# FFN up-projection reworked as a seven-product block multiplication, with the down projection in two groups and SBUF pools rebalanced

A Trainium2 kernel in Tile, reviewed for correctness before it was run.

## The reference

~~~python
import jax, jax.numpy as jnp
from jax import lax
import numpy as np
D_MODEL = 1024
BATCH = 1
SEQ = 512
DEPTH = 2
SB_HEADS = 4
SB_HEAD_DIM = 64
Q_BLOCK = 128
RET_HEADS = 4
RET_QK_DIM = 64
RET_V_DIM = 128
RET_CHUNK = 128
ROPE_BASE = 10000.0
POOL_GROUPS = 4
POOL_GROUP_DIM = 64
POOL_WINDOWS = (2, 4, 8, 16)
N_BRANCHES = 3
D_FF = 2816
EPS = 1e-6
SB_W = SB_HEADS * SB_HEAD_DIM
RET_QK_W = RET_HEADS * RET_QK_DIM
RET_V_W = RET_HEADS * RET_V_DIM
POOL_W = POOL_GROUPS * POOL_GROUP_DIM
SPLITS = (SB_W, SB_W, SB_W, RET_QK_W, RET_QK_W, RET_V_W, RET_V_W, POOL_W, N_BRANCHES * D_MODEL)
D_IN = SB_W * 3 + RET_QK_W * 2 + RET_V_W * 2 + POOL_W + N_BRANCHES * D_MODEL
kernel_name = "hybrid_sb_retention_pool_macaron"
def rmsnorm(x, g):
    xf = x.astype(jnp.float32)
    y = xf * lax.rsqrt(jnp.mean(xf * xf, axis=-1, keepdims=True) + EPS)
    return (y * g.astype(jnp.float32)).astype(x.dtype)
def swiglu_half(h, w1, w3, w2):
    return 0.5 * ((jax.nn.silu(h @ w1) * (h @ w3)) @ w2)
def stick_breaking_attention(q, k, v):
    B, S, H, dh = q.shape
    qf = (q.astype(jnp.float32) * (dh ** -0.5)).transpose(0, 2, 1, 3)
    kf = k.astype(jnp.float32).transpose(0, 2, 1, 3)
    vf = v.astype(jnp.float32).transpose(0, 2, 1, 3)
    nb = S // Q_BLOCK
    q_blocks = qf.reshape(B, H, nb, Q_BLOCK, dh).transpose(2, 0, 1, 3, 4)
    key_pos = jnp.arange(S)
    def block(args):
        qb, start = args
        z = jnp.einsum('bhqd,bhkd->bhqk', qb, kf)
        q_pos = start + jnp.arange(Q_BLOCK)
        mask = key_pos[None, :] < q_pos[:, None]
        log_beta = jax.nn.log_sigmoid(z)
        log_fail = jnp.where(mask, log_beta - z, 0.0)
        after = lax.cumsum(log_fail, axis=3, reverse=True) - log_fail
        w = jnp.where(mask, jnp.exp(log_beta + after), 0.0)
        return jnp.einsum('bhqk,bhkd->bhqd', w, vf)
    out = lax.map(block, (q_blocks, jnp.arange(nb) * Q_BLOCK))
    return out.transpose(1, 0, 3, 2, 4).reshape(B, S, H * dh)
def rotary(x, cos, sin):
    half = x.shape[-1] // 2
    x1, x2 = x[..., :half], x[..., half:]
    c = cos[None, :, None, :]
    s = sin[None, :, None, :]
    return jnp.concatenate([x1 * c - x2 * s, x2 * c + x1 * s], axis=-1)
def retention(q, k, v, g):
    B, S, H, dk = q.shape
    dv = v.shape[-1]
    half = dk // 2
    pos = jnp.arange(S, dtype=jnp.float32)
    inv_freq = ROPE_BASE ** (-jnp.arange(half, dtype=jnp.float32) / half)
    ang = pos[:, None] * inv_freq[None, :]
    cos, sin = jnp.cos(ang), jnp.sin(ang)
    qf = rotary(q.astype(jnp.float32), cos, sin)
    kf = rotary(k.astype(jnp.float32), cos, sin) * (dk ** -0.5)
    vf = v.astype(jnp.float32)
    log_gamma = jnp.log(1.0 - 2.0 ** (-5.0 - jnp.arange(H, dtype=jnp.float32)))
    C = RET_CHUNK
    N = S // C
    qc = qf.reshape(B, N, C, H, dk)
    kc = kf.reshape(B, N, C, H, dk)
    vc = vf.reshape(B, N, C, H, dv)
    idx = jnp.arange(C, dtype=jnp.float32)
    diff = idx[:, None] - idx[None, :]
    causal = diff >= 0
    decay = jnp.where(causal[None], jnp.exp(jnp.where(causal, diff, 0.0)[None] * log_gamma[:, None, None]), 0.0)
    scores = jnp.einsum('bnihd,bnjhd->bnhij', qc, kc) * decay
    intra = jnp.einsum('bnhij,bnjhe->bnihe', scores, vc)
    k_decay = jnp.exp((C - 1 - idx)[:, None] * log_gamma[None, :])
    kv = jnp.einsum('bnjhd,bnjhe->nbhde', kc * k_decay[:, :, None], vc)
    chunk_decay = jnp.exp(C * log_gamma)[None, :, None, None]
    def step(state, kv_n):
        return chunk_decay * state + kv_n, state
    _, states = lax.scan(step, jnp.zeros((B, H, dk, dv), jnp.float32), kv)
    q_decay = jnp.exp((idx + 1)[:, None] * log_gamma[None, :])
    cross = jnp.einsum('bnihd,nbhde->bnihe', qc * q_decay[:, :, None], states)
    y = (intra + cross).reshape(B, S, H, dv)
    y = y * lax.rsqrt(jnp.mean(y * y, axis=-1, keepdims=True) + EPS)
    return y.reshape(B, S, H * dv) * jax.nn.silu(g.astype(jnp.float32))
def pool_mixer(u, w_pool, pool_scale):
    B, S, _ = u.shape
    uf = u.astype(jnp.float32).reshape(B, S, POOL_GROUPS, POOL_GROUP_DIM)
    cs = jnp.concatenate([jnp.zeros((B, 1, POOL_GROUPS, POOL_GROUP_DIM), jnp.float32),
                          jnp.cumsum(uf, axis=1)], axis=1)
    t = jnp.arange(S)
    win = jnp.array(POOL_WINDOWS)
    lo = jnp.maximum(t[:, None] + 1 - win[None, :], 0)
    count = (t[:, None] + 1 - lo).astype(jnp.float32)
    cs_lo = cs[:, lo, jnp.arange(POOL_GROUPS)[None, :], :]
    mean = (cs[:, 1:] - cs_lo) / count[None, :, :, None]
    y = jnp.einsum('bsgc,gce->bsge', mean - uf, w_pool.astype(jnp.float32))
    return y.reshape(B, S, POOL_W) * pool_scale.astype(jnp.float32)
def setup_inputs(seed: int = 0) -> dict:
    key = jax.random.key(seed)
    ks = jax.random.split(key, 20)
    def w(k, shape, fan_in):
        return jax.random.normal(k, shape, jnp.float32) * (fan_in ** -0.5)
    def gain(k, shape):
        return 1.0 + 0.02 * jax.random.normal(k, shape, jnp.float32)
    return {
        "x": jax.random.normal(ks[0], (BATCH, SEQ, D_MODEL), jnp.float32),
        "g_ffn1": gain(ks[1], (DEPTH, D_MODEL)),
        "w1_ffn1": w(ks[2], (DEPTH, D_MODEL, D_FF), D_MODEL),
        "w3_ffn1": w(ks[3], (DEPTH, D_MODEL, D_FF), D_MODEL),
        "w2_ffn1": w(ks[4], (DEPTH, D_FF, D_MODEL), D_FF),
        "g_mix": gain(ks[5], (DEPTH, D_MODEL)),
        "w_in": w(ks[6], (DEPTH, D_MODEL, D_IN), D_MODEL),
        "w_branch_sb": w(ks[7], (DEPTH, SB_W, D_MODEL), SB_W),
        "w_branch_ret": w(ks[8], (DEPTH, RET_V_W, D_MODEL), RET_V_W),
        "w_branch_pool": w(ks[9], (DEPTH, POOL_W, D_MODEL), POOL_W),
        "w_pool": w(ks[10], (DEPTH, POOL_GROUPS, POOL_GROUP_DIM, POOL_GROUP_DIM), POOL_GROUP_DIM),
        "pool_scale": gain(ks[11], (DEPTH, POOL_W)),
        "w_out": w(ks[12], (DEPTH, D_MODEL, D_MODEL), D_MODEL),
        "g_ffn2": gain(ks[13], (DEPTH, D_MODEL)),
        "w1_ffn2": w(ks[14], (DEPTH, D_MODEL, D_FF), D_MODEL),
        "w3_ffn2": w(ks[15], (DEPTH, D_MODEL, D_FF), D_MODEL),
        "w2_ffn2": w(ks[16], (DEPTH, D_FF, D_MODEL), D_FF),
        "g_final": gain(ks[17], (D_MODEL,)),
    }
def reference(x, g_ffn1, w1_ffn1, w3_ffn1, w2_ffn1, g_mix, w_in, w_branch_sb, w_branch_ret,
              w_branch_pool, w_pool, pool_scale, w_out, g_ffn2, w1_ffn2, w3_ffn2, w2_ffn2, g_final):
    B, S, D = x.shape
    split_points = [int(p) for p in np.cumsum(SPLITS)[:-1]]
    for l in range(DEPTH):
        x = x + swiglu_half(rmsnorm(x, g_ffn1[l]), w1_ffn1[l], w3_ffn1[l], w2_ffn1[l])
        h = rmsnorm(x, g_mix[l])
        proj = h @ w_in[l]
        q_sb, k_sb, v_sb, q_r, k_r, v_r, g_r, u_p, gate = jnp.split(proj, split_points, axis=-1)
        y_sb = stick_breaking_attention(q_sb.reshape(B, S, SB_HEADS, SB_HEAD_DIM),
                                        k_sb.reshape(B, S, SB_HEADS, SB_HEAD_DIM),
                                        v_sb.reshape(B, S, SB_HEADS, SB_HEAD_DIM))
        y_ret = retention(q_r.reshape(B, S, RET_HEADS, RET_QK_DIM),
                          k_r.reshape(B, S, RET_HEADS, RET_QK_DIM),
                          v_r.reshape(B, S, RET_HEADS, RET_V_DIM), g_r)
        y_pool = pool_mixer(u_p, w_pool[l], pool_scale[l])
        gates = jax.nn.sigmoid(gate.astype(jnp.float32)).reshape(B, S, N_BRANCHES, D)
        merged = (gates[:, :, 0] * (y_sb @ w_branch_sb[l].astype(jnp.float32))
                  + gates[:, :, 1] * (y_ret @ w_branch_ret[l].astype(jnp.float32))
                  + gates[:, :, 2] * (y_pool @ w_branch_pool[l].astype(jnp.float32)))
        x = x + merged.astype(x.dtype) @ w_out[l]
        x = x + swiglu_half(rmsnorm(x, g_ffn2[l]), w1_ffn2[l], w3_ffn2[l], w2_ffn2[l])
    return rmsnorm(x, g_final)
_drawn_inputs = setup_inputs
def setup_inputs(seed=0):
    import zlib
    import numpy as np
    out = dict(_drawn_inputs(seed))
    spreads = {}
    factors = {'g_ffn1': 4.123, 'pool_scale': 20.561, 'g_ffn2': 30.424, 'g_final': 23.808, 'g_mix': 3.659}
    for name, (base, spread) in spreads.items():
        noise = np.random.default_rng([zlib.crc32(name.encode()), seed]).standard_normal(out[name].shape)
        drawn = base * np.exp(spread * noise) if base else spread * noise
        out[name] = __import__('jax').numpy.asarray(drawn.astype(out[name].dtype))
    for name, factor in factors.items():
        out[name] = (out[name] * factor).astype(out[name].dtype)
    return out
~~~

## The kernel before

This version passed the check below.

~~~python
from contextlib import ExitStack
import numpy as np
import concourse.bass as bass
import concourse.tile as tile
from concourse import mybir
from concourse._compat import with_exitstack
F32 = mybir.dt.float32
F32R = mybir.dt.float32r
AF = mybir.ActivationFunctionType
ALU = mybir.AluOpType
PSUM = bass.MemoryType.PSUM
P = 128
D = 1024
S = 512
L = 2
DFF = 2816
EPS = 1e-6
KD = D // P
KF = DFF // P
NB = S // P
HD = 64
NH = 4
WINDOWS = (2, 4, 8, 16)
W2_PIECES = (8, 8, 6)
N_TABLES = 6
class Trunk:
    def __init__(self, ctx, tc, a):
        self.nc, self.tc, self.a = tc.nc, tc, a
        pool = lambda name, bufs, **k: ctx.enter_context(tc.tile_pool(name=name, bufs=bufs, **k))
        self.const = pool("const", 1)
        self.whi = pool("whi", 3)
        self.wlo = pool("wlo", 3)
        self.raw = pool("raw", 4)
        self.big = pool("big", 27)
        self.sc = pool("sc", 8)
        self.nrm = pool("nrm", 1)
        self.ps = pool("ps", 8, space=PSUM)
        self.n = 0
    def nm(self, s):
        self.n += 1
        return f"{s}_{self.n}"
    def sb(self, pool, dt=F32, w=S):
        return pool.tile([P, w], dt, tag=pool.name, name=self.nm(pool.name))
    def pair(self, dt=F32):
        return self.big.tile([P, 2, S], dt, tag="big", name=self.nm("big"))
    def acc(self, tag="ps"):
        return self.ps.tile([P, S], F32, tag=tag, bufs={"ps": 3, "po": 1}[tag], name=self.nm(tag))
    def acc2(self):
        return self.ps.tile([P, 2, S], F32, tag="mx", bufs=2, name=self.nm("mx"))
    def unit(self, src, n):
        nc = self.nc
        if self.ready:
            out, self.ready = self.ready, None
            return out
        hi = self.whi.tile([P, 8 * P], F32R, tag="whi", name=self.nm("whi"))
        lo = self.wlo.tile([P, 8 * P], F32R, tag="wlo", name=self.nm("wlo"))
        raw = self.raw.tile([P, 8 * P], F32, tag="raw", name=self.nm("raw"))
        nc.sync.dma_start(raw[:, :n], src)
        self.split(hi[:, :n], lo[:, :n], raw[:, :n])
        return hi, lo
    def split(self, hi, lo, src):
        self.nc.scalar.copy(hi, src)
        self.nc.vector.tensor_sub(lo, src, hi.bitcast(F32))
    def parts(self, src):
        t, n = self.pair(F32R), src.shape[1]
        self.split(t[:, 0, :n], t[:, 1, :n], src)
        return t[:, 0, :n], t[:, 1, :n]
    def mm3(self, out, w, x, first, last):
        mm = self.nc.tensor.matmul
        mm(out, w[0], x[0], start=first, stop=False)
        mm(out, w[0], x[1], start=False, stop=False)
        mm(out, w[1], x[0], start=False, stop=last)
    def pin(self, instruction):
        self.tc.keep_in_program_order(instruction)
    def table_set(self, name):
        self.pin(self.nc.scalar.preload_act_table_set(name))
    def setup(self):
        nc, a, c = self.nc, self.a, self.const
        self.table_set("silu_and_others")
        self.x = c.tile([P, KD, S], F32, name="x")
        self.xh = c.tile([P, KD, S], F32R, name="xh")
        self.xl = c.tile([P, KD, S], F32R, name="xl")
        self.gains = c.tile([P, 7, KD], F32, name="gains")
        nc.scalar.dma_start(self.gains[:], a["gains"])
        self.ready = self.start()
        self.ones = c.tile([P, P], F32, name="ones")
        nc.vector.memset(self.ones[:], 1.0)
        self.ones_r = c.tile([P, P], F32R, name="ones_r")
        nc.vector.tensor_copy(self.ones_r[:], self.ones[:])
        self.eps = c.tile([P, 1], F32, name="eps")
        nc.vector.memset(self.eps[:], EPS)
    def constants(self):
        nc, a, c = self.nc, self.a, self.const
        self.pscale = c.tile([P, L, 2], F32, name="pscale")
        self.misc = c.tile([P, 2, 17], F32, name="misc")
        t = self.sb(self.sc)
        for dst, src in ((self.pscale[:], "pscale"), (self.misc[:], "misc"), (t[:, :P], "ntri")):
            self.pin(nc.scalar.dma_start(dst, a[src]))
        nc.vector.memset(t[:, P : 2 * P], -1.0)
        self.ntri = c.tile([P, P], F32R, name="ntri")
        nc.vector.tensor_copy(self.ntri[:], t[:, :P])
        self.nones = c.tile([P, P], F32R, name="nones")
        nc.vector.tensor_copy(self.nones[:], t[:, P : 2 * P])
    def start(self):
        nc, a = self.nc, self.a
        raw = self.raw.tile([P, 8 * P], F32, tag="raw", name=self.nm("raw"))
        hi = self.whi.tile([P, 8 * P], F32R, tag="whi", name=self.nm("whi"))
        lo = self.wlo.tile([P, 8 * P], F32R, tag="wlo", name=self.nm("wlo"))
        cuts, step = (0, 2, 8), (1, 2)
        for i in range(2):
            w = slice(cuts[i] * P, cuts[i + 1] * P)
            nc.sync.dma_start(raw[:, w], a["w1_ffn1"][0, 0][:, w])
            for k in range(cuts[i], cuts[i + 1], step[i]):
                ks = slice(k, k + step[i])
                nc.sync.dma_start(self.x[:, ks], a["xT"][ks].rearrange("k p s -> p k s"))
        for k in range(0, KD, 2):
            w = slice(k * P, (k + 2) * P)
            self.split(hi[:, w], lo[:, w], raw[:, w])
            for j in (k, k + 1):
                self.scale_gain(j, 0)
        return hi, lo
    def square(self, j):
        nc = self.nc
        if j == 0:
            self.sumsq = self.nrm.tile([P, S], F32, tag="sumsq", name=self.nm("sumsq"))
            self.pin(nc.scalar.activation(self.sumsq[:], self.x[:, 0], AF.Square))
        else:
            sq = self.sb(self.sc)
            self.pin(nc.scalar.activation(sq[:], self.x[:, j], AF.Square))
            nc.vector.tensor_add(self.sumsq[:], self.sumsq[:], sq[:])
    def scale_gain(self, j, i):
        nc = self.nc
        g = self.gains[:, i, j : j + 1]
        nc.scalar.activation(self.xh[:, j], self.x[:, j], AF.Copy, scale=g)
        nc.vector.scalar_tensor_tensor(
            self.xl[:, j], self.x[:, j], g, self.xh[:, j].bitcast(F32), ALU.mult, ALU.subtract
        )
    def feed(self, j, i):
        self.scale_gain(j, i)
        self.square(j)
    def sums(self, out, parts):
        for i, part in enumerate(parts):
            self.nc.tensor.matmul(out, self.ones_r[:], part[:], start=i == 0, stop=i == 1)
    def norm(self, tokens=False):
        nc = self.nc
        parts = self.sb(self.sc, F32R), self.sb(self.sc, F32R)
        self.split(parts[0][:], parts[1][:], self.sumsq[:])
        def factor(out, ps):
            nc.scalar.activation(out, ps, AF.Sqrt, bias=self.eps[:], scale=1.0 / D)
            nc.vector.reciprocal(out, out)
        if tokens:
            ps = self.acc()
            for b in range(NB):
                for i, part in enumerate(parts):
                    nc.tensor.matmul(
                        ps[:, 2 * b : 2 * b + 2], part[:, b * P : (b + 1) * P], self.ones_r[:, :2],
                        start=i == 0, stop=i == 1,
                    )
            self.rst = self.nrm.tile([P, 2 * NB], F32, tag="rst", name=self.nm("rst"))
            factor(self.rst[:], ps[:, : 2 * NB])
        ps = self.acc()
        self.sums(ps[:], parts)
        self.rs = self.nrm.tile([P, S], F32, tag="rs", name=self.nm("rs"))
        factor(self.rs[:], ps[:])
    def project(self, out, src):
        w = self.unit(src, 8 * P)
        for k in range(KD):
            ks = slice(k * P, (k + 1) * P)
            self.mm3(out, (w[0][:, ks], w[1][:, ks]), (self.xh[:, k], self.xl[:, k]), k == 0, k == KD - 1)
            if k == KD // 2 - 1:
                yield
    def ffn(self, l, which, nxt):
        nc, a = self.nc, self.a
        hs = []
        for f in range(KF):
            p = self.acc2()
            for i, w in enumerate(("w1", "w3")):
                for _ in self.project(p[:, i], a[f"{w}_{which}"][l, f]):
                    pass
            if f == 0:
                if nxt == 1:
                    for k in range(KD):
                        self.square(k)
                self.norm()
                if nxt == 1:
                    self.constants()
            t = self.sb(self.sc)
            nc.vector.tensor_mul(t[:], p[:, 0], self.rs[:])
            nc.scalar.activation(t[:], t[:], AF.Silu)
            nc.vector.tensor_mul(t[:], p[:, 1], t[:])
            hs.append(self.parts(t[:]))
        if nxt < 6:
            for d in range(KD):
                ps = self.acc()
                self.down(ps[:], self.w2(l, which, d), hs, slice(0, S))
                self.residual(d, ps[:], slice(0, S))
                self.feed(d, nxt)
        return hs
    def w2(self, l, which, d):
        k = 0
        for n in W2_PIECES:
            yield self.unit(self.a[f"w2_{which}"][l, d][:, k * P : (k + n) * P], n * P)
            k += n
    def down(self, out, ws, hs, t, hook=None):
        k = 0
        for n, w in zip(W2_PIECES, ws):
            for i in range(n):
                s = slice(i * P, (i + 1) * P)
                self.mm3(out, (w[0][:, s], w[1][:, s]), (hs[k][0][:, t], hs[k][1][:, t]), k == 0, k == KF - 1)
                k += 1
            if hook and k == W2_PIECES[0]:
                hook()
    def residual(self, d, ps, t):
        nc = self.nc
        u = self.sb(self.sc)
        nc.vector.scalar_tensor_tensor(u[:, t], ps, 0.5, self.rs[:, t], ALU.mult, ALU.mult)
        nc.vector.tensor_add(self.x[:, d, t], self.x[:, d, t], u[:, t])
    def last(self, l, which, hs, out):
        nc = self.nc
        for d in range(KD - 1):
            ps = self.acc()
            self.down(ps[:], self.w2(l, which, d), hs, slice(0, S))
            self.residual(d, ps[:], slice(0, S))
            self.square(d)
        ws = list(self.w2(l, which, KD - 1))
        self.table_set("sqrt_and_others")
        sums = self.acc2()
        half = S // 2
        cols = [slice(0, half), slice(half, S)]
        rs = [None, None]
        def factor(i):
            sq = self.sb(self.sc)
            nc.scalar.activation(sq[:, :half], self.x[:, KD - 1, cols[i]], AF.Square)
            nc.tensor.matmul(sums[:, i, :half], self.ones[:], self.sumsq[:, cols[i]], start=True, stop=False)
            nc.tensor.matmul(sums[:, i, :half], self.ones[:], sq[:, :half], start=False, stop=True)
            rs[i] = self.sb(self.sc)
            nc.scalar.activation(rs[i][:, :half], sums[:, i, :half], AF.Sqrt, bias=self.eps[:], scale=1.0 / D)
            nc.vector.reciprocal(rs[i][:, :half], rs[i][:, :half])
        def results(i):
            for k in range(0, KD, 2):
                y = self.pair()
                for j in range(2):
                    g, x, r = self.gains[:, 6, k + j : k + j + 1], self.x[:, k + j, cols[i]], rs[i][:, :half]
                    o = y[:, j, :half]
                    if k + j in (2, 3, 4):
                        nc.scalar.activation(o, x, AF.Copy, scale=g)
                        nc.gpsimd.tensor_mul(o, o, r)
                    else:
                        nc.vector.scalar_tensor_tensor(o, x, g, r, ALU.mult, ALU.mult)
                (nc.sync if k % 4 else nc.scalar).dma_start(
                    out[k : k + 2, :, cols[i]].rearrange("k p s -> p k s"), y[:, :, :half]
                )
        for i in range(2):
            ps = self.acc()
            self.down(ps[:, :half], ws, hs, cols[i], hook=(lambda: factor(0)) if i else None)
            if i:
                results(0)
            self.residual(KD - 1, ps[:, :half], cols[i])
        factor(1)
        results(1)
    def scaled(self, out, ps, factor=None):
        if factor is None:
            self.nc.vector.tensor_mul(out, ps, self.rs[:])
        else:
            self.nc.vector.scalar_tensor_tensor(out, ps, factor, self.rs[:], ALU.mult, ALU.mult)
    def values(self, src, dst, parts):
        nc = self.nc
        ws = [self.unit(src[:, i * 8 * P : (i + 1) * 8 * P], 8 * P) for i in range(2)]
        out = [self.pair(F32R if parts else F32).rearrange("p a (b n) -> p (a b) n", b=2) for _ in range(1 + parts)]
        for b in range(NB):
            ps = self.acc()
            for k in range(KD):
                w, ks = ws[k // 4], slice((k % 4) * 256, (k % 4 + 1) * 256)
                t = slice(b * P, (b + 1) * P)
                self.mm3(
                    ps[:, :256], (self.xh[:, k, t], self.xl[:, k, t]), (w[0][:, ks], w[1][:, ks]),
                    k == 0, k == KD - 1,
                )
            r = self.rst[:, 2 * b : 2 * b + 1]
            nc.scalar.activation(out[0][:, b], ps[:, :256], AF.Copy, scale=r)
            if parts:
                nc.vector.scalar_tensor_tensor(
                    out[1][:, b], ps[:, :256], r, out[0][:, b].bitcast(F32), ALU.mult, ALU.subtract
                )
            if b == NB - 1:
                dst.append(out)
            yield
    def stacked(self, dst, t, twice, tables=None):
        nc = self.nc
        if tables:
            sw = self.sb(self.sc)
            for i in range(4):
                nc.sync.dma_start(sw[32 * i : 32 * i + 32, :], t[32 * (i ^ 1) : 32 * (i ^ 1) + 32, :])
            nc.vector.tensor_mul(t[:], t[:], tables[0])
            yield
            yield
            nc.vector.tensor_mul(sw[:], sw[:], tables[1])
            nc.vector.tensor_add(t[:], t[:], sw[:])
        both = [self.sb(self.sc) for _ in range(2)]
        for h in range(2):
            for i in range(2):
                nc.sync.dma_start(both[h][i * HD : (i + 1) * HD], t[h * HD : (h + 1) * HD])
        yield
        yield
        if twice:
            for b in both:
                dst.append(self.parts(b[:]))
        else:
            o = self.pair(F32R)
            low = slice(HD, P)
            for h, b in enumerate(both):
                nc.scalar.copy(o[:, h], b[:])
                nc.vector.tensor_sub(o[low, h], b[low], o[low, h].bitcast(F32))
                dst.append(o[:, h])
        yield
    def scores(self, out, q, k, jb, base, first=True):
        for i, part in enumerate(q):
            self.nc.tensor.matmul(
                out, k[:, jb * P : (jb + 1) * P], part[:, base:], start=first and i == 0, stop=True,
                skip_group_check=True,
            )
    def stick_breaking(self, q, k, v, ys):
        nc = self.nc
        mm = nc.tensor.matmul
        half = S // 2
        steps = [(c, g) for c in range(2) for g in (2, 1, 0)]
        zs, sps, ws, total, later, po = {}, {}, {}, {}, {}, {}
        def mask(t, n, base):
            nc.gpsimd.affine_select(
                t[:, :, :n], t[:, :, :n], pattern=[[0, 2], [1, n]], compare_op=ALU.is_gt, fill=0.0, base=base,
                channel_multiplier=-1,
            )
        def masked(t, g):
            if g < 2:
                mask(t, P, 0)
            else:
                mask(t[:, :, :half], half, -P)
                mask(t[:, :, half:], P, 0)
        def first(c, g):
            n = S - (g % 2) * P
            z = zs[c, g] = self.acc2()
            for h in range(2):
                if g < 2:
                    self.scores(z[:, h, :n], q[2 * c + h], k[2 * c + h], g, g * P)
                else:
                    self.scores(z[:, h, :half], q[2 * c + h], k[2 * c + h], 3, half)
                    self.scores(z[:, h, half:], q[2 * c + h], k[2 * c + h], 2, half, False)
            t, hi, lo = self.pair(), self.pair(F32R), self.pair(F32R)
            nc.scalar.activation(t[:, :, :n], z[:, :, :n], AF.Abs)
            nc.scalar.activation(t[:, :, :n], t[:, :, :n], AF.Exp, scale=-1.0)
            nc.scalar.activation(t[:, :, :n], t[:, :, :n], AF.Ln, bias=1.0)
            nc.vector.scalar_tensor_tensor(t[:, :, :n], z[:, :, :n], 0.0, t[:, :, :n], ALU.max, ALU.add)
            masked(t, g)
            if g == 2:
                a = total[c] = self.sb(self.sc).rearrange("p (a n) -> p a n", a=2)
                b = self.pair(F32R)
                nc.vector.tensor_add(a, t[:, :, :half], t[:, :, half:])
                self.split(b[:, :, :half], b[:, :, half:], a)
                later[c, 1] = [b[:, :, :half], b[:, :, half:]]
            self.split(hi[:, :, :n], lo[:, :, :n], t[:, :, :n])
            sps[c, g] = [hi[:, :, :n], lo[:, :, :n]]
            if g == 2:
                later[c, 2] = [hi[:, :, :half], lo[:, :, :half]]
            elif g == 1:
                nc.vector.tensor_add(t[:, :, P:n], t[:, :, P:n], total[c])
                b = [self.pair(F32R) for _ in range(2)]
                later[c, 0] = [b[0][:, :, :n], b[1][:, :, :n]]
                self.split(*later[c, 0], t[:, :, :n])
        def second(c, g):
            n = S - (g % 2) * P
            z = zs.pop((c, g))
            for h in range(2):
                for w, parts in ((self.ntri, sps[c, g]), (self.nones, later[c, g])):
                    for part in parts:
                        x = part[:, h]
                        mm(z[:, h, n - x.shape[1] : n], w[:], x, start=False, stop=True, skip_group_check=True)
            del sps[c, g], later[c, g]
            w = ws[c, g] = self.pair()
            nc.scalar.activation(w[:, :, :n], z[:, :, :n], AF.Exp)
            masked(w, g)
        def third(c, g):
            if g == 2:
                po[c] = self.acc("po")
            w = ws.pop((c, g))
            for jb, start in ((3, P), (2, half)) if g == 2 else ((g, 0),):
                cols = slice(start, start + S - jb * P)
                for h in range(2):
                    r = slice(h * HD, (h + 1) * HD)
                    mm(
                        po[c][r, jb * P :], v[:, jb, (2 * c + h) * HD : (2 * c + h + 1) * HD], w[:, h, cols],
                        start=jb == 3, stop=True, skip_group_check=True,
                    )
            if g == 0:
                ys.append(self.parts(po[c][:]))
        for i in range(len(steps) + 2):
            for stage, f in ((2, third), (1, second), (0, first)):
                if 0 <= i - stage < len(steps):
                    f(*steps[i - stage])
            yield
    def retention(self, h, decay, q, k, v, g, ys):
        nc = self.nc
        half = S // 2
        y = self.acc("po")
        def values(jb, st, base):
            e = slice((h % 2) * P, (h % 2 + 1) * P)
            self.mm3(y[:, base:], [p[:, jb, e] for p in v], st, jb == 0, jb == NB - 1)
        s = self.acc2()
        self.scores(s[:, 0], q, k, 0, 0)
        self.scores(s[:, 1, : S - P], q, k, 1, P)
        st0, st1 = self.sb(self.sc), self.sb(self.sc)
        nc.vector.tensor_mul(st0[:], s[:, 0], decay)
        nc.vector.tensor_mul(st1[:, : S - P], s[:, 1, : S - P], decay[:, : S - P])
        st0, st1 = self.parts(st0[:]), self.parts(st1[:, : S - P])
        yield
        s = self.acc2()
        self.scores(s[:, 0, :half], q, k, 2, half)
        self.scores(s[:, 0, half:], q, k, 3, half, False)
        st2 = self.sb(self.sc)
        nc.gpsimd.memset(st2[:, half : half + P], 0.0)
        nc.vector.tensor_mul(st2[:, :half], s[:, 0, :half], decay[:, :half])
        nc.vector.tensor_mul(st2[:, half + P :], s[:, 0, half + P :], decay[:, :P])
        st2 = self.parts(st2[:])
        yield
        values(0, st0, 0)
        values(1, st1, P)
        yield
        values(2, [p[:, :half] for p in st2], half)
        values(3, [p[:, half:] for p in st2], half)
        t, yt = self.sb(self.sc), self.sb(self.sc)
        nc.scalar.activation(t[:], y[:], AF.Square)
        nc.scalar.copy(yt[:], y[:])
        yield
        ms = self.acc2()
        parts = self.sb(self.sc, F32R), self.sb(self.sc, F32R)
        self.split(parts[0][:], parts[1][:], t[:])
        self.sums(ms[:, 0], parts)
        nc.scalar.activation(t[:], ms[:, 0], AF.Sqrt, bias=self.eps[:], scale=1.0 / P)
        nc.vector.reciprocal(t[:], t[:])
        nc.gpsimd.tensor_mul(yt[:], yt[:], g[:])
        nc.vector.tensor_mul(t[:], yt[:], t[:])
        ys.append(self.parts(t[:]))
        yield
    def pool_mixer(self, l, c, u):
        nc = self.nc
        w = self.sb(self.sc, w=P)
        nc.vector.memset(w[:], 0.0)
        for i in range(2):
            r = slice(i * HD, (i + 1) * HD)
            nc.scalar.dma_start(w[r, r], self.a["w_pool"][l, 2 * c + i])
        rows, m, sums = slice(0, P), 1, u
        for i in range(2):
            while m < WINDOWS[2 * c + i]:
                wide = self.sb(self.sc)
                nc.vector.tensor_copy(wide[:], sums[:])
                nc.vector.tensor_add(wide[rows, m:], sums[rows, m:], sums[rows, : S - m])
                m, sums = 2 * m, wide
            rows = slice(HD, P)
        m = WINDOWS[2 * c + 1]
        mean = self.sb(self.sc)
        nc.vector.tensor_scalar_mul(mean[:], sums[:], self.misc[:, c, 16:17])
        nc.vector.tensor_mul(mean[:, :16], sums[:, :16], self.misc[:, c, :16])
        nc.vector.tensor_sub(mean[:], mean[:], u[:])
        ps = self.acc2()[:, 0]
        nc.tensor.matmul(ps, w[:], mean[:], start=True, stop=True)
        y = self.pair(F32R)
        s = self.pscale[:, l, c : c + 1]
        nc.scalar.activation(y[:, 0], ps, AF.Copy, scale=s)
        nc.vector.scalar_tensor_tensor(y[:, 1], ps, s, y[:, 0].bitcast(F32), ALU.mult, ALU.subtract)
        return y[:, 0], y[:, 1]
    def mixers(self, l, nxt):
        nc, a = self.nc, self.a
        qc, vs, gates = a["w_qc"][l], a["w_v"][l], a["w_gate"][l]
        scale = HD**-0.5
        q, k, v, u, rq, rk, rv, g, gs, pairs, pending = ([] for _ in range(11))
        ys, yr, yp = [], [], []
        tables = []
        def load_tables(n):
            while len(tables) < n:
                t = self.pair()
                for j in range(2):
                    nc.scalar.dma_start(t[:, j], a["tables"][len(tables)])
                    tables.append(t[:, j])
        def projected(src, use):
            ps = self.acc()
            yield from self.project(ps[:], src)
            use(ps[:])
            yield
        def chunk(dst, src):
            def use(ps):
                i = len(dst) % 2
                if i == 0:
                    pairs.append(self.pair())
                dst.append(pairs[-1][:, i])
                self.scaled(dst[-1], ps)
            return projected(src, use)
        def heads(dst, ps, factor, twice, rotary):
            t = self.sb(self.sc)
            self.scaled(t[:], ps, factor)
            pending.append(self.stacked(dst, t, twice, tables if rotary else None))
        def stacked(dst, src, factor, twice, rotary=False):
            return projected(src, lambda ps: heads(dst, ps, factor, twice, rotary))
        def first():
            ps = self.acc2()
            yield from self.project(ps[:, 0], qc[0])
            yield from self.project(ps[:, 1], qc[2])
            self.norm(tokens=True)
            heads(q, ps[:, 0], scale, True, False)
            heads(k, ps[:, 1], None, False, False)
            yield from self.values(vs[0], v, False)
            yield from stacked(q, qc[1], scale, True)
        def projections():
            yield from stacked(k, qc[3], None, False)
            load_tables(2)
            for c in range(2):
                yield from chunk(u, qc[8 + c])
            for c in range(2):
                yield from stacked(rq, qc[4 + c], None, True, True)
                yield from stacked(rk, qc[6 + c], scale, False, True)
                yield from self.values(vs[1 + c], rv, True)
            load_tables(N_TABLES)
            for h in range(NH):
                yield from chunk(g, a["w_g"][l, h])
            for i in range(3 * KD):
                yield from chunk(gs, gates[i])
        def chain():
            self.table_set("natural_log_exp_and_others")
            for _ in self.stick_breaking(q, k, v[0][0], ys):
                yield 4
            for c in range(2):
                yp.append(self.pool_mixer(l, c, u[c]))
                yield 1
            for t in g:
                nc.scalar.activation(t, t, AF.Silu)
            for h in range(NH):
                for _ in self.retention(h, tables[2 + h], rq[h], rk[h], rv[h // 2], g[h], yr):
                    yield 1
        def run(work, n):
            for _ in range(n):
                if next(work, "end") == "end":
                    return
                for p in list(pending):
                    if next(p, "end") == "end":
                        pending.remove(p)
        run(first(), S)
        work = projections()
        for n in chain():
            run(work, n)
        merged = []
        for d in range(KD):
            while len(gs) < 3 * d + 3:
                run(work, 1)
            mine = gs[3 * d : 3 * d + 3]
            w = self.unit(a["w_branch"][l, d], 8 * P)
            i = 0
            for t, y in zip(mine, (ys, yr, yp)):
                nc.scalar.activation(t, t, AF.Sigmoid)
                ps = self.acc()
                for j, yk in enumerate(y):
                    s = slice(i * P, (i + 1) * P)
                    self.mm3(ps[:], (w[0][:, s], w[1][:, s]), yk, j == 0, j == len(y) - 1)
                    i += 1
                nc.vector.tensor_mul(t, ps[:], t)
            t = mine[0]
            nc.vector.tensor_add(t, t, mine[1])
            nc.vector.tensor_add(t, t, mine[2])
            merged.append(self.parts(t))
        for d in range(KD):
            w = self.unit(a["w_out"][l, d], 8 * P)
            ps = self.acc()
            for k in range(KD):
                s = slice(k * P, (k + 1) * P)
                self.mm3(ps[:], (w[0][:, s], w[1][:, s]), merged[k], k == 0, k == KD - 1)
            nc.vector.tensor_add(self.x[:, d], self.x[:, d], ps[:])
            self.feed(d, nxt)
    def run(self, out):
        nc = self.nc
        self.setup()
        for l in range(L):
            self.ffn(l, "ffn1", 3 * l + 1)
            self.mixers(l, 3 * l + 2)
            hs = self.ffn(l, "ffn2", 3 * l + 3)
        self.last(L - 1, "ffn2", hs, out)
@with_exitstack
def trunk_kernel(ctx: ExitStack, tc: tile.TileContext, args: dict, out: bass.AP):
    Trunk(ctx, tc, args).run(out)
def _chunks(w, n=P):
    l, k, m = w.shape
    w = w.reshape(l, k // P, P, m // n, n).transpose(0, 3, 2, 1, 4)
    return np.ascontiguousarray(w).reshape(l, m // n, P, k // P * n)
def _per_partition(v):
    v = v.reshape(*v.shape[:-1], v.shape[-1] // P, P)
    return np.ascontiguousarray(np.moveaxis(v, -1, 0))
def _constants():
    half = HD // 2
    pos = np.arange(S, dtype=np.float32)
    inv = (10000.0 ** (-np.arange(half, dtype=np.float64) / half)).astype(np.float32)
    ang = (inv[:, None] * pos[None, :]).astype(np.float64)
    cos, sin = np.cos(ang), np.sin(ang)
    tables = [np.tile(cos, (4, 1)), np.tile(np.concatenate([-sin, sin]), (2, 1))]
    i, j = np.arange(S)[None, :], np.arange(P)[:, None]
    for h in range(NH):
        tables.append(np.where(i >= j, np.exp(np.maximum(i - j, 0) * np.log1p(-(2.0 ** (-5 - h)))), 0.0))
    misc = np.zeros((P, 2, 17))
    for g, win in enumerate(WINDOWS):
        rows = slice((g % 2) * HD, (g % 2 + 1) * HD)
        misc[rows, g // 2, :16] = 1.0 / np.minimum(np.arange(16) + 1, win)
        misc[rows, g // 2, 16] = 1.0 / win
    ntri = -(np.arange(P)[:, None] >= np.arange(P)[None, :]).astype(np.float32)
    return {"tables": np.stack(tables).astype(np.float32), "misc": misc.astype(np.float32), "ntri": ntri}
def kernel(**inputs):
    import concourse.bacc as _bacc
    from concourse.bass_utils import run_bass_kernel_spmd as _run
    t = {k: np.asarray(v) for k, v in inputs.items()}
    arrays = _constants()
    arrays["xT"] = np.ascontiguousarray(t["x"][0].T).reshape(KD, P, S)
    for which in ("ffn1", "ffn2"):
        for w in ("w1", "w3", "w2"):
            arrays[f"{w}_{which}"] = _chunks(t[f"{w}_{which}"])
    w_in = t["w_in"]
    qc = np.concatenate([w_in[:, :, :512], w_in[:, :, 768:1280], w_in[:, :, 2304:2560]], axis=2)
    arrays["w_qc"] = _chunks(qc)
    arrays["w_v"] = _chunks(np.concatenate([w_in[:, :, 512:768], w_in[:, :, 1280:1792]], axis=2), 256)
    arrays["w_g"] = _chunks(w_in[:, :, 1792:2304])
    gate = w_in[:, :, 2560:].reshape(L, D, 3, KD, P).transpose(0, 1, 3, 2, 4)
    arrays["w_gate"] = _chunks(gate.reshape(L, D, 3 * D))
    arrays["w_branch"] = _chunks(np.concatenate([t["w_branch_sb"], t["w_branch_ret"], t["w_branch_pool"]], axis=1))
    arrays["w_out"] = _chunks(t["w_out"])
    arrays["w_pool"] = np.ascontiguousarray(t["w_pool"])
    norms = [t[n][l] for l in range(L) for n in ("g_ffn1", "g_mix", "g_ffn2")] + [t["g_final"]]
    arrays["gains"] = _per_partition(np.stack(norms))
    arrays["pscale"] = _per_partition(t["pool_scale"])
    nc = _bacc.Bacc("TRN2", target_bir_lowering=False, num_devices=1, dynamic_dma_scratch_size=1024)
    args = {
        n: nc.dram_tensor(f"in_{n}", v.shape, mybir.dt.from_np(v.dtype), kind="ExternalInput").ap()
        for n, v in arrays.items()
    }
    out = nc.dram_tensor("out", (KD, P, S), F32, kind="ExternalOutput").ap()
    with tile.TileContext(nc) as tc:
        trunk_kernel(tc, args, out)
    r = _run(nc, [{f"in_{n}": v for n, v in arrays.items()}], core_ids=[0])
    y = r.results[0]["out"]
    return np.ascontiguousarray(y.reshape(D, S).T)[None]
~~~

## The change

The change cuts TensorE work in both SwiGLU layers. Tokens, the contraction dimension and pairs of output chunks are each split in two, and each 2x2 block product is formed from seven products instead of eight by the Winograd form of Strassen's scheme. The first quad of each FFN stays plain, so the PE has work while the norm factor and the activation sums are made. The hidden activations are consumed in two groups to bound SBUF, and the split activations, attention output and tables move to pools that fit the new lifetimes.

~~~diff
--- before.py
+++ after.py
@@ -20,9 +20,11 @@
 NB = S // P
 HD = 64
 NH = 4
 WINDOWS = (2, 4, 8, 16)
-W2_PIECES = (8, 8, 6)
+QUADS = KF // 2
+GROUPS = (range(0, 6), range(6, QUADS))
+PIECE = 8
 N_TABLES = 6
 class Trunk:
     def __init__(self, ctx, tc, a):
         self.nc, self.tc, self.a = tc.nc, tc, a
@@ -30,9 +32,11 @@
         self.const = pool("const", 1)
         self.whi = pool("whi", 3)
         self.wlo = pool("wlo", 3)
         self.raw = pool("raw", 4)
-        self.big = pool("big", 27)
+        self.sums_of = pool("sums_of", 3)
+        self.cc = pool("cc", 1)
+        self.big = pool("big", 31)
         self.sc = pool("sc", 8)
         self.nrm = pool("nrm", 1)
         self.ps = pool("ps", 8, space=PSUM)
         self.n = 0
@@ -51,13 +55,17 @@
         nc = self.nc
         if self.ready:
             out, self.ready = self.ready, None
             return out
+        return self.in_parts(self.load(src, n), n)
+    def load(self, src, n=8 * P):
+        raw = self.raw.tile([P, 8 * P], F32, tag="raw", name=self.nm("raw"))
+        self.nc.sync.dma_start(raw[:, :n], src)
+        return raw
+    def in_parts(self, w, n=8 * P):
         hi = self.whi.tile([P, 8 * P], F32R, tag="whi", name=self.nm("whi"))
         lo = self.wlo.tile([P, 8 * P], F32R, tag="wlo", name=self.nm("wlo"))
-        raw = self.raw.tile([P, 8 * P], F32, tag="raw", name=self.nm("raw"))
-        nc.sync.dma_start(raw[:, :n], src)
-        self.split(hi[:, :n], lo[:, :n], raw[:, :n])
+        self.split(hi[:, :n], lo[:, :n], w[:, :n])
         return hi, lo
     def split(self, hi, lo, src):
         self.nc.scalar.copy(hi, src)
         self.nc.vector.tensor_sub(lo, src, hi.bitcast(F32))
@@ -77,10 +85,9 @@
     def setup(self):
         nc, a, c = self.nc, self.a, self.const
         self.table_set("silu_and_others")
         self.x = c.tile([P, KD, S], F32, name="x")
-        self.xh = c.tile([P, KD, S], F32R, name="xh")
-        self.xl = c.tile([P, KD, S], F32R, name="xl")
+        self.xp = [None] * KD
         self.gains = c.tile([P, 7, KD], F32, name="gains")
         nc.scalar.dma_start(self.gains[:], a["gains"])
         self.ready = self.start()
         self.ones = c.tile([P, P], F32, name="ones")
@@ -108,9 +115,9 @@
         lo = self.wlo.tile([P, 8 * P], F32R, tag="wlo", name=self.nm("wlo"))
         cuts, step = (0, 2, 8), (1, 2)
         for i in range(2):
             w = slice(cuts[i] * P, cuts[i + 1] * P)
-            nc.sync.dma_start(raw[:, w], a["w1_ffn1"][0, 0][:, w])
+            nc.sync.dma_start(raw[:, w], a["up_ffn1"][0, 0, 0][:, w])
             for k in range(cuts[i], cuts[i + 1], step[i]):
                 ks = slice(k, k + step[i])
                 nc.sync.dma_start(self.x[:, ks], a["xT"][ks].rearrange("k p s -> p k s"))
         for k in range(0, KD, 2):
@@ -130,12 +137,12 @@
             nc.vector.tensor_add(self.sumsq[:], self.sumsq[:], sq[:])
     def scale_gain(self, j, i):
         nc = self.nc
         g = self.gains[:, i, j : j + 1]
-        nc.scalar.activation(self.xh[:, j], self.x[:, j], AF.Copy, scale=g)
-        nc.vector.scalar_tensor_tensor(
-            self.xl[:, j], self.x[:, j], g, self.xh[:, j].bitcast(F32), ALU.mult, ALU.subtract
-        )
+        t = self.pair(F32R)
+        hi, lo = self.xp[j] = t[:, 0], t[:, 1]
+        nc.scalar.activation(hi, self.x[:, j], AF.Copy, scale=g)
+        nc.vector.scalar_tensor_tensor(lo, self.x[:, j], g, hi.bitcast(F32), ALU.mult, ALU.subtract)
     def feed(self, j, i):
         self.scale_gain(j, i)
         self.square(j)
     def sums(self, out, parts):
@@ -165,65 +172,167 @@
     def project(self, out, src):
         w = self.unit(src, 8 * P)
         for k in range(KD):
             ks = slice(k * P, (k + 1) * P)
-            self.mm3(out, (w[0][:, ks], w[1][:, ks]), (self.xh[:, k], self.xl[:, k]), k == 0, k == KD - 1)
+            self.mm3(out, (w[0][:, ks], w[1][:, ks]), self.xp[k], k == 0, k == KD - 1)
             if k == KD // 2 - 1:
                 yield
-    def ffn(self, l, which, nxt):
-        nc, a = self.nc, self.a
-        hs = []
-        for f in range(KF):
+    def plain(self, l, which, q, between):
+        nc = self.nc
+        up = self.a[f"up_{which}"][l, q]
+        hs = self.pair(F32R), self.pair(F32R)
+        for n in range(2):
             p = self.acc2()
-            for i, w in enumerate(("w1", "w3")):
-                for _ in self.project(p[:, i], a[f"{w}_{which}"][l, f]):
-                    pass
-            if f == 0:
-                if nxt == 1:
-                    for k in range(KD):
-                        self.square(k)
-                self.norm()
-                if nxt == 1:
-                    self.constants()
+            for half in range(2):
+                w = self.unit(up[2 * half + n], 8 * P)
+                for i in range(2):
+                    for k in range(4):
+                        s = slice((4 * i + k) * P, (4 * i + k + 1) * P)
+                        self.mm3(
+                            p[:, i], (w[0][:, s], w[1][:, s]), self.xp[4 * half + k],
+                            half == 0 and k == 0, half == 1 and k == 3,
+                        )
+            if n == 0:
+                between()
             t = self.sb(self.sc)
+            u = self.sb(self.sc)
             nc.vector.tensor_mul(t[:], p[:, 0], self.rs[:])
             nc.scalar.activation(t[:], t[:], AF.Silu)
-            nc.vector.tensor_mul(t[:], p[:, 1], t[:])
-            hs.append(self.parts(t[:]))
-        if nxt < 6:
+            nc.vector.tensor_mul(u[:], p[:, 1], self.rs[:])
+            nc.vector.tensor_mul(t[:], u[:], t[:])
+            self.split(hs[0][:, n], hs[1][:, n], t[:])
+        return hs
+    def x_parts(self, i):
+        nc = self.nc
+        half = S // 2
+        xn = [self.pair() for _ in range(4)]
+        for j in range(KD):
+            g = self.gains[:, i, j : j + 1]
+            nc.vector.scalar_tensor_tensor(xn[j // 2][:, j % 2], self.x[:, j], g, self.rs[:], ALU.mult, ALU.mult)
+        out = {}
+        def part(name, j, src):
+            t = self.pair(F32R)
+            hi, lo = (t[:, n].rearrange("p (a s) -> p a s", a=2) for n in range(2))
+            self.split(hi, lo, src)
+            out.setdefault(name, []).extend((hi[:, n], lo[:, n]) for n in range(2))
+        sums = []
+        for j in range(2):
+            a11, a21, a12, a22 = (xn[n][:, :, c * half : (c + 1) * half] for n in (j, j + 2) for c in range(2))
+            s = [self.sb(self.sc).rearrange("p (a s) -> p a s", a=2) for _ in range(4)]
+            q, s2, s3, s4 = s
+            nc.vector.tensor_sub(q, a22, a21)
+            nc.vector.scalar_tensor_tensor(s2, q, -1.0, a11, ALU.mult, ALU.subtract)
+            part("a11", j, a11)
+            part("s2", j, s2)
+            part("a12", j, a12)
+            nc.vector.tensor_sub(s3, a11, a21)
+            part("s3", j, s3)
+            part("q", j, q)
+            part("a22", j, a22)
+            nc.vector.scalar_tensor_tensor(s4, s2, -1.0, a12, ALU.mult, ALU.subtract)
+            part("s4", j, s4)
+        return out
+    def product(self, out, w, x, first):
+        mm = self.nc.tensor.matmul
+        for i in range(2):
+            for k in range(4):
+                s = slice((4 * i + k) * P, (4 * i + k + 1) * P)
+                for j, (a, b) in enumerate(((0, 0), (0, 1), (1, 0))):
+                    mm(
+                        out[:, i], w[a][:, s], x[k][b], start=first and i + k + j == 0, stop=True,
+                        skip_group_check=True,
+                    )
+    def seven(self, l, which, q, x):
+        nc = self.nc
+        up = self.a[f"up_{which}"][l, q]
+        b11, b12 = self.load(up[0]), self.load(up[1])
+        b22, b21 = self.load(up[3]), self.load(up[2])
+        by_w = lambda ap: ap.rearrange("p (w s) -> p w s", w=2)
+        a = by_w(self.acc()[:])
+        be = self.acc2()
+        b, e = by_w(be[:, 0]), by_w(be[:, 1])
+        v1, u2, u3 = (by_w(self.sb(self.sc)[:]) for _ in range(3))
+        cc = self.cc.tile([P, 2, 4, S // 2], F32, tag="cc", name=self.nm("cc"))
+        def total(x, y):
+            t = self.sb(self.sums_of, w=8 * P)
+            nc.vector.tensor_add(t[:], x[:], y[:])
+            return t
+        self.product(a, self.in_parts(b11), x["a11"], True)
+        nc.scalar.copy(v1, a)
+        t1 = total(b11, b12)
+        t2 = total(t1, b22)
+        self.product(b, self.in_parts(t2), x["s2"], True)
+        nc.vector.tensor_add(u2, b, v1)
+        self.product(a, self.in_parts(b21), x["a12"], False)
+        nc.scalar.activation(cc[:, 0, 0], a[:, 0], AF.Silu)
+        nc.scalar.copy(cc[:, 1, 0], a[:, 1])
+        t3 = total(b12, b22)
+        self.product(b, self.in_parts(t3), x["s3"], False)
+        nc.vector.tensor_add(u3, b, v1)
+        self.product(e, self.in_parts(t1), x["q"], True)
+        nc.vector.scalar_tensor_tensor(cc[:, :, 3], e, -1.0, u3, ALU.mult, ALU.subtract)
+        t4 = total(t2, b21)
+        self.product(b, self.in_parts(t4), x["a22"], False)
+        nc.vector.tensor_add(cc[:, :, 1], b, v1)
+        self.product(e, self.in_parts(b22), x["s4"], False)
+        nc.vector.scalar_tensor_tensor(cc[:, :, 2], e, -1.0, u2, ALU.mult, ALU.subtract)
+        nc.scalar.activation(cc[:, 0, 1:], cc[:, 0, 1:], AF.Silu)
+        nc.vector.tensor_mul(cc[:, 0], cc[:, 0], cc[:, 1])
+        hs = self.pair(F32R), self.pair(F32R)
+        flat = cc[:, 0].rearrange("p c s -> p (c s)")
+        self.split(hs[0].rearrange("p a s -> p (a s)"), hs[1].rearrange("p a s -> p (a s)"), flat)
+        return hs
+    def ffn(self, l, which, nxt):
+        def between():
+            if nxt == 1:
+                for k in range(KD):
+                    self.square(k)
+            self.norm()
+            if nxt == 1:
+                self.constants()
+        x = None
+        for g, quads in enumerate(GROUPS):
+            hs = []
+            for q in quads:
+                if q == 0:
+                    h = self.plain(l, which, q, between)
+                    x = self.x_parts(nxt - 1)
+                else:
+                    h = self.seven(l, which, q, x)
+                hs.extend((h[0][:, n], h[1][:, n]) for n in range(2))
+            final = g == len(GROUPS) - 1
+            if final and nxt == 6:
+                return hs
             for d in range(KD):
                 ps = self.acc()
-                self.down(ps[:], self.w2(l, which, d), hs, slice(0, S))
+                self.down(ps[:], self.w2(l, which, d, g), hs, slice(0, S))
                 self.residual(d, ps[:], slice(0, S))
-                self.feed(d, nxt)
-        return hs
-    def w2(self, l, which, d):
-        k = 0
-        for n in W2_PIECES:
-            yield self.unit(self.a[f"w2_{which}"][l, d][:, k * P : (k + n) * P], n * P)
-            k += n
+                if final:
+                    self.feed(d, nxt)
+    def w2(self, l, which, d, g):
+        for k in range(2 * GROUPS[g].start, 2 * GROUPS[g].stop, PIECE):
+            n = min(PIECE, 2 * GROUPS[g].stop - k)
+            yield n, self.unit(self.a[f"w2_{which}"][l, d][:, k * P : (k + n) * P], n * P)
     def down(self, out, ws, hs, t, hook=None):
         k = 0
-        for n, w in zip(W2_PIECES, ws):
+        for n, w in ws:
             for i in range(n):
                 s = slice(i * P, (i + 1) * P)
-                self.mm3(out, (w[0][:, s], w[1][:, s]), (hs[k][0][:, t], hs[k][1][:, t]), k == 0, k == KF - 1)
+                self.mm3(out, (w[0][:, s], w[1][:, s]), (hs[k][0][:, t], hs[k][1][:, t]), k == 0, k == len(hs) - 1)
                 k += 1
-            if hook and k == W2_PIECES[0]:
+            if hook and k == PIECE:
                 hook()
     def residual(self, d, ps, t):
-        nc = self.nc
-        u = self.sb(self.sc)
-        nc.vector.scalar_tensor_tensor(u[:, t], ps, 0.5, self.rs[:, t], ALU.mult, ALU.mult)
-        nc.vector.tensor_add(self.x[:, d, t], self.x[:, d, t], u[:, t])
+        x = self.x[:, d, t]
+        self.nc.vector.scalar_tensor_tensor(x, ps, 0.5, x, ALU.mult, ALU.add)
     def last(self, l, which, hs, out):
         nc = self.nc
         for d in range(KD - 1):
             ps = self.acc()
-            self.down(ps[:], self.w2(l, which, d), hs, slice(0, S))
+            self.down(ps[:], self.w2(l, which, d, 1), hs, slice(0, S))
             self.residual(d, ps[:], slice(0, S))
             self.square(d)
-        ws = list(self.w2(l, which, KD - 1))
+        ws = list(self.w2(l, which, KD - 1, 1))
         self.table_set("sqrt_and_others")
         sums = self.acc2()
         half = S // 2
         cols = [slice(0, half), slice(half, S)]
@@ -272,9 +381,9 @@
             for k in range(KD):
                 w, ks = ws[k // 4], slice((k % 4) * 256, (k % 4 + 1) * 256)
                 t = slice(b * P, (b + 1) * P)
                 self.mm3(
-                    ps[:, :256], (self.xh[:, k, t], self.xl[:, k, t]), (w[0][:, ks], w[1][:, ks]),
+                    ps[:, :256], [p[:, t] for p in self.xp[k]], (w[0][:, ks], w[1][:, ks]),
                     k == 0, k == KD - 1,
                 )
             r = self.rst[:, 2 * b : 2 * b + 1]
             nc.scalar.activation(out[0][:, b], ps[:, :256], AF.Copy, scale=r)
@@ -324,8 +433,9 @@
         mm = nc.tensor.matmul
         half = S // 2
         steps = [(c, g) for c in range(2) for g in (2, 1, 0)]
         zs, sps, ws, total, later, po = {}, {}, {}, {}, {}, {}
+        out = self.cc.tile([P, 2, 2, S], F32R, tag="cc", name=self.nm("cc"))
         def mask(t, n, base):
             nc.gpsimd.affine_select(
                 t[:, :, :n], t[:, :, :n], pattern=[[0, 2], [1, n]], compare_op=ALU.is_gt, fill=0.0, base=base,
                 channel_multiplier=-1,
@@ -390,9 +500,10 @@
                         po[c][r, jb * P :], v[:, jb, (2 * c + h) * HD : (2 * c + h + 1) * HD], w[:, h, cols],
                         start=jb == 3, stop=True, skip_group_check=True,
                     )
             if g == 0:
-                ys.append(self.parts(po[c][:]))
+                self.split(out[:, c, 0], out[:, c, 1], po[c][:])
+                ys.append((out[:, c, 0], out[:, c, 1]))
         for i in range(len(steps) + 2):
             for stage, f in ((2, third), (1, second), (0, first)):
                 if 0 <= i - stage < len(steps):
                     f(*steps[i - stage])
@@ -475,9 +586,9 @@
         ys, yr, yp = [], [], []
         tables = []
         def load_tables(n):
             while len(tables) < n:
-                t = self.pair()
+                t = self.sb(self.sums_of, w=2 * S).rearrange("p (a s) -> p a s", a=2)
                 for j in range(2):
                     nc.scalar.dma_start(t[:, j], a["tables"][len(tables)])
                     tables.append(t[:, j])
         def projected(src, use):
@@ -586,8 +697,11 @@
 def _chunks(w, n=P):
     l, k, m = w.shape
     w = w.reshape(l, k // P, P, m // n, n).transpose(0, 3, 2, 1, 4)
     return np.ascontiguousarray(w).reshape(l, m // n, P, k // P * n)
+def _quads(*ws):
+    w = np.stack(ws).reshape(2, L, 2, KD // 2, P, QUADS, 2, P)
+    return np.ascontiguousarray(w.transpose(1, 5, 2, 6, 4, 0, 3, 7)).reshape(L, QUADS, 4, P, 8 * P)
 def _per_partition(v):
     v = v.reshape(*v.shape[:-1], v.shape[-1] // P, P)
     return np.ascontiguousarray(np.moveaxis(v, -1, 0))
 def _constants():
@@ -613,10 +727,10 @@
     t = {k: np.asarray(v) for k, v in inputs.items()}
     arrays = _constants()
     arrays["xT"] = np.ascontiguousarray(t["x"][0].T).reshape(KD, P, S)
     for which in ("ffn1", "ffn2"):
-        for w in ("w1", "w3", "w2"):
-            arrays[f"{w}_{which}"] = _chunks(t[f"{w}_{which}"])
+        arrays[f"w2_{which}"] = _chunks(t[f"w2_{which}"])
+        arrays[f"up_{which}"] = _quads(t[f"w1_{which}"], t[f"w3_{which}"])
     w_in = t["w_in"]
     qc = np.concatenate([w_in[:, :, :512], w_in[:, :, 768:1280], w_in[:, :, 2304:2560]], axis=2)
     arrays["w_qc"] = _chunks(qc)
     arrays["w_v"] = _chunks(np.concatenate([w_in[:, :, 512:768], w_in[:, :, 1280:1792]], axis=2), 256)
~~~

## The check

The check is the build for the chip, then a run in the instruction-level simulator with its race detector on. The run must end, and the outputs must be finite and agree with the reference within bounds. The ways it can end:

A. it passes
B. a data race: two accesses to the same memory (SBUF, PSUM or DRAM) that nothing orders, a PSUM bank conflict among them
C. a semaphore race: a wait that different increments can meet, or an increment or clear that is not ordered with a wait and can change what the wait sees
D. deadlock or hang: instructions wait on each other for ever, whether the build finds the cycle, the simulator stops, or the run times out
E. NaN or inf turns up in an output or on the way
F. wrong values: finite, but they differ from the reference by more than the check allows
G. a read of memory that was never written or still holds another tile's data, or an access out of bounds
H. the build refuses the kernel: no space, an operand or instruction that the hardware rules do not allow, or a check of the builder such as low-precision accumulation
I. the chip stops the program with an error

## The review, before the run

**Block algebra.** `t1=b11+b12`, `t2=t1+b22`, `t3=b12+b22` and `t4=t2+b21` are Winograd's sums with b12 and b21 negated. The activation side matches: `q=a22-a21`, `s2=-q-a11`, `s3=a11-a21`, `s4=-s2-a12`.
- Bank `a` ends as a11·b11 + a12·b21 = c11.
- `cc[:, :, 1]` = P6+P7+a22·t4+P1 = c21.
- `cc[:, :, 2]` = -(P5+P3)-(P1+P6) = c12.
- `cc[:, :, 3]` = -P5-(P1+P6+P7) = c22.

Flattening index c gives (chunk, token half), which is the layout of `hs`.

**Weight layout.** `_quads` ends as (L, quad, half, n, P, w, k, col). So `up[2*half+n]` and column `(4*i+k)*P` are right in both `plain` and `product`. The first unit, `up_ffn1[0,0,0]`, is the one `start` preloads into `self.ready`.

**Norm factor.** `plain` scales both projections by `rs`, and `x_parts` folds gain and `rs` into `xn`. `residual` therefore rightly drops `rs`. The gain index `nxt - 1` gives 0, 2, 3, 5. All `x_parts` values are formed before group 0 changes `self.x`.

**PSUM.** Tags use 3+1+4 = 8 banks, as before. In `product` only the first matmul of a fresh bank has `start`. It clears the whole bank's written bits, so the `i=1` half overwrites first and then adds; the Trainium skill's PSUM page states this rule. Later calls with `first=False` find the bits set. `b` and `e` are separate banks of `be`. The two interleaved groups in `plain` are also in separate banks. Each VectorE instruction reads at most one PSUM tensor.

**Small pools, live tiles in program order.**
- `raw`: b11, b12, b22, b21 make 4 of 4.
- `sums_of`: t1, t2, t3 make 3 of 3. t1 ends at `in_parts(t1)`, before t4. The three table tiles are live only in the mixers.
- `cc`: one tile. The attention `out` lives until the merge ends, before the next `seven`.
- `sc`: at most 4 in `x_parts` and 3 in `seven`.

**`big`, 31 slots.**
- `x_parts` holds hs 2 + xn 4 + parts 14 = 20, or 28 if `xp` is not yet released.
- Group 0 holds 14 + 12 = 26. Group 1 holds 14 + 10 = 24.
- In the mixers `xp` holds 8 throughout. The heaviest point in stick breaking is 14 projection tiles plus 6 temporaries, so 28. Retention reaches about 20 + 8. The merge stays lower.

Each allocation needs only slots whose last users come earlier in the code, so slots cannot deadlock.

**Down projection.** Group 0 uses pieces 8+4 and group 1 uses 8+2. `k == len(hs) - 1` closes each group. In `last`, `hook` fires once at `k == PIECE`, and `ws` is a list, so it survives two passes.

**Reads and ordering.** Every column of `cc` is written before the in-place Silu and the multiply. `rs` is written in `between`, ahead of its readers. All new accesses go through Tile tiles, so Tile derives their ordering; there is no manual semaphore.

**Space, the place that deserves the least trust.** Estimated bytes per partition: const 18880, whi and wlo 24576, raw 16384, sums_of 12288, cc 8192, big 126976, sc 16384, nrm 4128. The sum is 227808. Active SBUF is 229376, and the 1024-byte DMA scratch leaves 228352. It fits with about 544 bytes spare, provided nothing larger is reserved.

**Numerics.** Operands grow by at most a small factor through the sums. The three-pass hi/lo product is kept, so error should rise a few times over a near-fp32 level. That is unlikely to break the bounds.

Chances: A 80%, B 2%, C 1%, D 3%, E 1%, F 5%, G 2%, H 5%, I 1%.
Forecast: A

## The result

The version passed the check. It also gave the right result on a Trainium2 chip.

## Why

The version passed the check and gave the right result on a Trainium2 chip. No variant with a part left out was run, so the reasons below rest on the code. The slips named are not run.

**The algebra is exact.** With a and b as named in the code, the products a11·b11, s2·t2 and s3·t3 give P1+P6+P7 = a21·b11 - a22·(b11+b12+b22). Adding a22·t4, with `t4 = total(t2, b21)`, leaves a21·b11 + a22·b21, which is c21. The expressions with -1.0 and `ALU.subtract` give c12 and c22 the same way. One wrong sign in `s2` or `s4` would leave finite wrong values.

**The result order matches its readers.** `cc` holds c11, c21, c12, c22 at indices 0 to 3. `rearrange("p c s -> p (c s)")` then puts both token halves of chunk 0 before chunk 1, as `hs` expects. Storing c12 at index 1 would mix tokens with chunks.

**PSUM accumulation.** `a`, `b` and `e` are each one bank, split into two column halves by `by_w`. The start flag is `first and i + k + j == 0`, so each bank is cleared once per quad. The Trainium skill's PSUM page says a starting matmul clears the written bits of the whole bank over its quadrants, but not the data. A start at each `i` would have cleared the bits of half 0 after its sum was made. The next product with `first=False` would then overwrite that half instead of adding. Reading `a` in `nc.scalar.copy(v1, a)` and then adding to it is a read in the middle of a group, which Tile orders against the next matmul.

**Pool order.** `sums_of` has three slots and four totals per quad. `t4` is formed after `self.in_parts(t1)`, the last reader of `t1`. `in_parts(t3)`, the last reader of `t3`, also comes before it. Forming `t4` ahead of both would place its write ahead of every reader that frees a slot. `raw` holds exactly the four blocks of a quad. `cc` has one slot, and its two shapes both take 8192 bytes. The next quad's first write comes after the previous quad's `self.split` in code order, and the attention `out` is last read in the merge, before the next `seven`.

**Old and new activations.** `x_parts` reads `self.x` and `self.rs` right after the plain quad, before group 0's `residual` changes `self.x`. Group 0 calls no `feed`, so the squares and the gain-scaled parts for the next norm are taken from the final sum, not from the half-updated `self.x`. `rs` is applied once: inside `xn` for `seven`, after the matmuls for `plain`. Keeping it in `residual` as well would have scaled the output twice.

**Space.** The estimate is 227808 bytes of 228352, so one more `big` slot of 4096 bytes would not fit by that count. Moving the tables to `sums_of`, the attention output to `cc` and `xh`/`xl` into `big` is what makes room. The build accepted it.

**Not settled.** The runs do not show how much of the error bound the subtractions in the seven-product form use. They do not show the true peak of `big`, nor whether the kernel got faster.

## On a chip

A simulator pass does not by itself show that a chip will agree: the PSUM page of the Trainium skill says the chip does not guard the accumulation bits and gives wrong numbers with no error. Here a chip run is reported and its result was right, which answers this for that run. Speed is left open, as nothing shown measures it.

## The review in hindsight

The forecast was right. The deciding steps were the expansion of the block algebra, the remark that only the first matmul of a fresh bank has the start flag, and the check that `t1` ends "at `in_parts(t1)`, before t4". The space sum was also worked out in bytes, and the build agreed that the kernel fits.

One step was not shown in full, though nothing shows its figures to be wrong. The statement that each allocation "needs only slots whose last users come earlier in the code" holds only if tiles with later readers never fill all 31 `big` slots. For the mixers that rests on "14 projection tiles plus 6 temporaries", which was given as a total. The ticks of `run(work, n)` were not counted against the steps of `stick_breaking`. Such a count, for instance where `first` makes its hi, lo and later pairs while `xp` still holds eight tiles, would have closed this step for the mixers. The pass shows the slots suffice, but not the exact peak.

## What to carry to other kernels

When several sub-products share a PSUM bank, write down for each matmul whether it starts, adds or overwrites. A start clears the bits of the whole bank on the quadrants it writes, not only of its own columns. When a product scheme replaces a direct one, expand every output block symbolically and follow its index to the consumer. When pools are rebalanced, add the bytes, and check for every tag that a slot is freed by a reader earlier in the code than the write that needs it.
